# A change to a kernel

A Trainium2 kernel in raw Bass for eight cores. Each change is traced through the code before it is run; then its result is given, and at the end why.

## The inputs

From the reference program:

~~~python
D_MODEL = 1024
BATCH = 8
SEQ = 2048
DEPTH = 1
D_MIX = D_MODEL
N_DN_HEADS = 4
DN_HEAD_DIM = 128
D_DN = N_DN_HEADS * DN_HEAD_DIM
D_SC = D_MIX - D_DN
DN_CONV = 4
SC_CONV = 3
CHUNK = 64
D_FF = 4 * D_MODEL
EPS = 1e-6
D_IN = 4 * D_DN + 2 * N_DN_HEADS + 3 * D_SC
SPLIT_OFFSETS = (3 * D_DN, 4 * D_DN, 4 * D_DN + N_DN_HEADS, 4 * D_DN + 2 * N_DN_HEADS,
                 4 * D_DN + 2 * N_DN_HEADS + D_SC, 4 * D_DN + 2 * N_DN_HEADS + 2 * D_SC)
def setup_inputs(seed: int = 0) -> dict:
    key = jax.random.key(seed)
    ks = jax.random.split(key, 20)
    L, D = DEPTH, D_MODEL
    def nrm(k, shape, scale):
        return jax.random.normal(k, shape, jnp.float32) * scale
    def gain(k, shape):
        return 1.0 + 0.02 * jax.random.normal(k, shape, jnp.float32)
    dt = jnp.exp(jax.random.uniform(ks[9], (L, N_DN_HEADS), jnp.float32,
                                    float(np.log(1e-3)), float(np.log(1e-1))))
    return {
        "x": jax.random.normal(ks[0], (BATCH, SEQ, D), jnp.float32),
        "c": jax.random.normal(ks[1], (BATCH, D), jnp.float32),
        "w_ada": nrm(ks[2], (L, D, 6 * D), 0.5 * D ** -0.5),
        "b_ada": nrm(ks[3], (L, 6 * D), 0.01),
        "pre_mix_norm_w": gain(ks[4], (L, D)),
        "post_mix_norm_w": gain(ks[5], (L, D)),
        "w_in": nrm(ks[6], (L, D, D_IN), D ** -0.5),
        "dn_conv_w": nrm(ks[7], (L, DN_CONV, 3 * D_DN), DN_CONV ** -0.5),
        "dn_a_log": jnp.log(jax.random.uniform(ks[8], (L, N_DN_HEADS), jnp.float32, 1.0, 16.0)),
        "dn_dt_bias": dt + jnp.log(-jnp.expm1(-dt)),
        "dn_norm_w": gain(ks[10], (L, DN_HEAD_DIM)),
        "sc_conv_w": nrm(ks[11], (L, SC_CONV, D_SC), SC_CONV ** -0.5),
        "w_out": nrm(ks[12], (L, D_MIX, D), D_MIX ** -0.5),
        "pre_ffn_norm_w": gain(ks[13], (L, D)),
        "post_ffn_norm_w": gain(ks[14], (L, D)),
        "w_ff1": nrm(ks[15], (L, D, D_FF), D ** -0.5),
        "w_ff2": nrm(ks[16], (L, D_FF, D), D_FF ** -0.5),
    }
~~~

## The kernel

This version passes the check below. Parts that the changes do not touch are left out, as marked.

~~~python
import contextlib
import numpy as np
import ml_dtypes
import concourse.bass as bass
import concourse.mybir as mybir
from concourse.bass_utils import run_bass_kernel_spmd
F32 = mybir.dt.float32
BF16 = mybir.dt.bfloat16
ALU = mybir.AluOpType
AF = mybir.ActivationFunctionType
NCORES = 8
SEQ = 2048
D = 1024
DIN = 3592
NH = 4
DH = 128
DFF = 4096
EPS = 1e-6
NT = SEQ // 128
GT = 4
NGR = NT // GT
GTOK = GT * 128
NEG = -1e9
WIN_C0 = [0, 512, 1024, 1536, 2056, 2568, 3080]
WIN_Q, WIN_Z, WIN_B, WIN_C, WIN_H = 0, 3, 4, 5, 6
GATE_C0 = 2048
TB = 2
NG = NT // TB
NHS = 8
NBLK = NG * 4
NPRE = 4
NACC = 3
DN_STEPS = 25
def v4(ap):
    return ap.rearrange("p (h n) -> p h n", h=4)
def bc_inner(col4):
    return col4.unsqueeze(2).to_broadcast([128, 4, 128])
def bc_mid(m):
    return m.unsqueeze(1).to_broadcast([128, 4, 128])
class Ticks:
    def __init__(self):
        self.parts = [{}, {}, {}]
        self.now = 0
        self.small = set()
    def room(self, lag):
        while any(self.now + lag + d in self.small for d in (-1, 0, 1)):
            lag += 1
        self.small.add(self.now + lag)
        return lag
    def put(self, part, lag, step):
        self.parts[part].setdefault(self.now + lag, []).append(step)
    def listed(self):
        end = max(max(p) for p in self.parts if p) + 1
        return [s for n in range(end) for p in self.parts for s in p.get(n, [])]
def spread(items, a, b):
    return [(a + (b - a) * (i + 0.5) / len(items), it) for i, it in enumerate(items)]
def order_a():
    tk = Ticks()
    def half(kind, idx, part, second):
        tk.put(0, 0, (kind, idx, part, second))
        if not second:
            return
        if kind == "q":
            g, c = idx // 12, idx % 12
            tk.put(1, 0, ("q", idx, 0, 2))
            for j in range(3):
                tk.put(1, 1 + j, ("q", idx, 0, 3 + j))
            tk.put(1, 4, ("q", idx, 0, 6))
            tk.put(1, 5, ("q", idx, 0, 7))
            if c < 8 and c % 2 == 1:
                tk.put(1, 6, ("ssq", g * 4 + c // 2, 0, 0))
                tk.put(1, tk.room(7), ("ssq", g * 4 + c // 2, 0, 1))
            if c == 7:
                for k in range(3):
                    tk.put(1, 10 + k, ("gb", g, 0, k))
                lag = tk.room(13)
                for k in range(3):
                    tk.put(1, lag + k, ("gb", g, 0, 3 + k))
        elif kind == "z":
            tk.put(1, 0, ("z", idx, 0, 2))
            tk.put(1, 0, ("z", idx, 0, 3))
        elif kind == "sc":
            tk.put(1, 0, ("sc", idx, part, 2))
            if part == 1:
                for j in range(3):
                    tk.put(1, 1 + j, ("sc", idx, 1, 3 + j))
        elif kind == "op":
            tk.put(1, 0, ("op", idx, part, 2))
            tk.put(1, 1, ("op", idx, part, 3))
    def ln_group(g, at, gap):
        for p in range(2):
            t0 = g * GT + 2 * p
            base = at + p * 4 * gap
            for a in range(2):
                for k in range(3):
                    tk.put(1, base + a * gap + k, ("ln", t0 + a, 0, k))
            tk.put(1, base + 2 * gap + 2, ("ht", t0 // 2, 0, 0))
            tk.put(0, base + 2 * gap + 3, ("ht", t0 // 2, 0, 1))
    def place(t, k):
        if t == NT - 3:
            return t * DN_STEPS / 2.0 + k * 0.72
        if t == NT - 1:
            return t * DN_STEPS / 2.0 - 6.5 + k * 0.8
        return t * DN_STEPS / 2.0 + k
    delta = sorted([(place(t, k), t, k) for t in range(NT) for k in range(DN_STEPS)])
    ln_group(0, 0, 3)
    tk.now += 22
    at, ready, cur, since = 0, [], None, 0
    for r in range(NGR + 1):
        more = r < NGR
        tk.now += 1
        units = []
        if more:
            tk.put(0, 0, ("gates", r, 0, 0))
            tk.small.add(tk.now)
            units += spread([("q", r * 12 + c, 0) for c in range(12)], 0, 0.85)
        if r > 0:
            ss = []
            for i in range(4 * r - 4, 4 * r):
                ss += [("sc", i, 0), ("sc", i, 1), ("z", i, 0), ("sc", i, 2)]
            units += spread(ss, 0, 0.9)
        units = [it for _, it in sorted(units)]
        if r + 1 < NGR:
            ln_group(r + 1, 2, 6 if r > 0 else 3)
        ada = [("ada", j, 0, 0) for j in range(4, 12)] if r == 1 else []
        side = [[("lnb", t, 0, k)] for t in range(TB) for k in range(7)] if not more else []
        if side:
            side.append([("lnb", t, 0, 7) for t in range(TB)] + [("h2", 0, 0, 0)])
        n_dn = 0 if r == 0 else len([d for d in delta if d[0] < r * 50 or not more])
        n_tick = 2 * (len(units) + (8 if r > 1 else 2))
        start, t0 = at, tk.now
        while units or cur or at < n_dn or ada or side or (ready and not more):
            n = tk.now - t0
            if cur:
                half(*cur, 1)
                cur = None
            else:
                late = any(u[0] == "sc" for u in units)
                due = [x for x in ready if x[0] <= tk.now and not (x[1][1] // GT == r - 1 and (late or r == 1))]
                if due and (not units or since >= 3) and not any(tk.now + d in tk.small for d in range(3)):
                    cur, since = due[0][1], 0
                    ready.remove(due[0])
                elif units:
                    cur, since = units.pop(0), since + 1
                if cur:
                    half(*cur, 0)
            if ada and n % 7 == 4:
                tk.put(1, tk.room(0), ada.pop(0))
            if side and n >= 6 and not (units and side[0][0][1] > 0):
                for step in side.pop(0):
                    tk.put(1, 0, step)
            want = 2 * (n + 1) if not more else (n + 1) * (n_dn - start) // n_tick
            left = 2
            while at < n_dn and at - start < want and left > 0:
                _, t, k = delta[at]
                tk.put(2, 0, ("dn", t, 0, k))
                at += 1
                left -= 1
                if k == DN_STEPS - 1:
                    ready += [(tk.now + 3, ("op", t, nh)) for nh in range(2)]
            tk.now += 1
        if r == 0:
            tk.now += 8
    return tk.listed()
def order_b():
    out = []
    side_ln = [[("lnb", t, 0, k) for t in range(g * TB, g * TB + TB) for k in range(8)] + [("h2", g, 0, 0)] for g in range(NG)]
    out += [("ff1", 0, p, 0) for p in range(NHS // 2)]
    for b in range(NBLK):
        g = b // 4
        if b + 1 < NBLK:
            out += [("ff1", b + 1, p, 0) for p in range(NHS // 2)]
        for u in range(4):
            out.append(("ff2", b, u, 0))
            if b % 4 == 3 and u % 2 == 1:
                out += [("epi", g, u // 2, k) for k in range(5)]
            elif b % 4 < 3 and g + 1 < NG and not (b % 4 == 0 and u < 2):
                out += side_ln[g + 1][:2]
                side_ln[g + 1] = side_ln[g + 1][2:]
    assert not any(side_ln[1:])
    return out
OA = order_a()
OB = order_b()
RING = {}
for _s in OA:
    if (_s[0] in ("q", "z", "sc", "op") and _s[3] == 0) or _s[0] in ("gates", "ada") or (_s[0] == "ssq" and _s[3] == 1) or (_s[0] == "gb" and _s[3] == 3):
        RING[_s[:3]] = 4 + len(RING)
RING_USER = {n: key for key, n in RING.items()}
RING_DONE = {}
for _s in OA:
    if _s[:3] in RING and not (_s[0] in ("q", "z", "sc", "op") and _s[3] != 1) and not (_s[0] == "ssq" and _s[3] != 1) and not (_s[0] == "gb" and _s[3] != 3):
        RING_DONE[_s[:3]] = 5 + len(RING_DONE)
assert len(RING_DONE) == len(RING)
PRE_USE = {}
for _s in OA:
    if (_s[0] in ("q", "z") and _s[3] == 2) or (_s[0] == "sc" and _s[2:] == (0, 2)):
        PRE_USE[_s[:2]] = len(PRE_USE)
PRE_USER = {n: key for key, n in PRE_USE.items()}
ACC_USE = {}
for _s in OA:
    if (_s[0] == "q" and _s[3] == 2) or (_s[0] == "sc" and _s[2:] == (1, 3)):
        ACC_USE[_s[:2]] = len(ACC_USE)
ACC_USER = {n: key for key, n in ACC_USE.items()}
T0_USE = [(_s[0], _s[1]) for _s in OA if (_s[0] == "ht" and _s[3] == 0) or (_s[0] == "dn" and _s[3] == 24) or (_s[0] == "lnb" and _s[3] == 7 and _s[1] % 2 == 0)]
T1_USE = [(_s[0], _s[1]) for _s in OA if (_s[0] == "ht" and _s[3] == 0) or (_s[0] == "dn" and _s[3] == 2) or (_s[0] == "lnb" and _s[3] == 7 and _s[1] % 2 == 0)]
SM_AT = {}
for _s in OA:
    if _s[0] == "gates" or (_s[0] == "ssq" and _s[3] == 1) or (_s[0] == "gb" and _s[3] == 3):
        SM_AT[_s[:2]] = len(SM_AT) + 1
PE_MARKS = ["gr", "tr", "mk", "kk", "qk", "x0"]
for _k in range(1, 7):
    PE_MARKS += ["y%d" % _k] + (["x%d" % _k] if _k < 6 else []) + ["w%d" % _k]
PE_MARKS += ["s1", "pr", "o", "s3", "tro"]
ACT_MARKS = ["egr", "DT", "X0"]
for _k in range(1, 7):
    ACT_MARKS += (["X%d" % _k] if _k < 6 else []) + ["W%d" % _k]
ACT_MARKS += ["vn", "sq", "Sb", "oc"]
DVE_MARKS = ["vk", "qke", "BT", "att", "W0"] + ["Y%d" % _k for _k in range(1, 7)] + ["r", "S", "ov", "on", "onz"]
POOL_MARKS = ["grep", "dg", "pw"]
PE_AT = {m: i + 1 for i, m in enumerate(PE_MARKS)}
ACT_AT = {m: i + 1 for i, m in enumerate(ACT_MARKS)}
DVE_AT = {m: i + 1 for i, m in enumerate(DVE_MARKS)}
POOL_AT = {m: i + 1 for i, m in enumerate(POOL_MARKS)}
PD_FILLS = ["gr", "kk", "qk", "x0"]
for _k in range(1, 7):
    PD_FILLS += ["y%d" % _k] + (["x%d" % _k] if _k < 6 else []) + ["w%d" % _k]
PD_FILLS += ["s1", "pr", "o", "s3"]
PD_FREED = {"gr": ("act", "DT"), "kk": ("dve", "BT"), "qk": ("dve", "att"), "x0": ("act", "X0"),
            "s1": ("dve", "r"), "pr": ("act", "vn"), "o": ("dve", "on"), "s3": ("dve", "S")}
for _k in range(1, 7):
    PD_FREED.update({"y%d" % _k: ("dve", "Y%d" % _k), "x%d" % _k: ("act", "X%d" % _k), "w%d" % _k: ("act", "W%d" % _k)})
PD_NO = {m: i for i, m in enumerate(PD_FILLS)}
FF_AT = [("sc", NT - GT, 0, 2), ("z", NT - GT, 0, 2), [s for s in OA if s[0] == "sc" and s[2:] == (2, 2)][-1], ("dn", NT - 1, 0, 8)]
def build_program():
    nc = bass.Bass("TRN2", target_bir_lowering=False)
    def din(name, shape, dt=F32):
        return nc.dram_tensor(name, list(shape), dt, kind="ExternalInput").ap()
    x_d = din("x", [SEQ, D])
    ccol_d = din("ccol", [128, 8])
    wada_d = din("w_ada", [D, 6 * D]).rearrange("(kc p) n -> p kc n", p=128)
    badac_d = din("b_ada_col", [128, 6, 8])
    bada_d = din("b_ada", [6 * D])
    wprec_d = din("w_pre_col", [128, 8])
    wpreffnc_d = din("w_preffn_col", [128, 8])
    wpost_d = din("w_post", [D])
    wpostffn_d = din("w_postffn", [D])
    win_d = din("w_in", [D, DIN]).rearrange("(kc p) n -> p kc n", p=128)
    cw_d = din("dn_conv_col", [128, 12, 4])
    alog_d = din("dn_a_log", [NH])
    dtb_d = din("dn_dt_bias", [NH])
    nw_d = din("dn_norm_w", [DH]).rearrange("(p o) -> p o", o=1)
    scw_d = din("sc_conv_col", [128, 4, 3])
    wout_d = din("w_out", [D, D]).rearrange("(kc p) n -> p kc n", p=128)
    wff1_d = din("w_ff1", [D, DFF]).rearrange("(kc p) n -> p kc n", p=128)
    wff2_d = din("w_ff2", [DFF, D]).rearrange("(fc p) n -> p fc n", p=128)
    identb_d = din("ident_bf", [128, 128], BF16)
    tri_d = din("tri", [128, 128])
    masks_d = din("masks", [128, 8, 128], BF16)
    out_d = nc.dram_tensor("out", [SEQ, D], F32, kind="ExternalOutput").ap()
    st = contextlib.ExitStack()
    with st:
        TOTAL = 212736
        arena_t = st.enter_context(nc.sbuf_tensor("arena", [128, TOTAL // 2], BF16))
        class Arena:
            def __init__(self, base, size):
                self.base, self.size, self.cur = base, size, 0
            def alloc(self, nbytes, dt=BF16):
                nbytes = (nbytes + 15) // 16 * 16
                assert self.cur + nbytes <= self.size, (self.cur, nbytes, self.size)
                off = self.base + self.cur
                self.cur += nbytes
                ap = arena_t[:, off // 2:(off + nbytes) // 2]
                return ap.bitcast(F32) if dt == F32 else ap
        P_SZ, R1_SZ, R3_SZ, A_SZ = 16 * 1024, 64 * 1024, 34 * 1024, 64 * 1024
        BS_SZ = TOTAL - (P_SZ + R1_SZ + R3_SZ + A_SZ)
        R1_BASE, R3_BASE, A_BASE, BS_BASE = P_SZ, P_SZ + R1_SZ, P_SZ + R1_SZ + R3_SZ, P_SZ + R1_SZ + R3_SZ + A_SZ
        AP_ = Arena(0, P_SZ)
        R1 = arena_t[:, R1_BASE // 2:R3_BASE // 2]
        R3 = arena_t[:, R3_BASE // 2:A_BASE // 2]
        RA = arena_t[:, A_BASE // 2:BS_BASE // 2]
        WIN_BYTES = 8 * DIN * 2
        A1t = Arena(R1_BASE + WIN_BYTES, R1_SZ - WIN_BYTES)
        AA = Arena(A_BASE, A_SZ)
# ... lines 284 to 286 left out
        pbanks = [st.enter_context(nc.psum_tensor("pb%d" % i, [128, 512], F32)) for i in range(6)]
        pbanks = [t[:, :] for t in pbanks]
        ptbs = [st.enter_context(nc.psum_tensor("ptb%d" % i, [128, 1024], BF16)) for i in range(2)]
        ptbs = [t[:, :] for t in ptbs]
        PD = [pbanks[2:4], pbanks[4:6]]
# ... lines 292 to 326 left out
        hT3 = AA.alloc(8 * GTOK * 2).rearrange("p (k n) -> p k n", k=8)
        hTs = [ocatT[:, :, (g + 1) * GTOK:(g + 2) * GTOK] for g in range(NGR - 1)] + [hT3]
        wst2 = [hT3, wout_r[:, 4096:8192].rearrange("p (k n) -> p k n", k=8)]
        xin2 = wout_r[:, 2048:4096].bitcast(F32)
        PREB = (GTOK + 3) * 4
        PRE = [AA.alloc(PREB, F32) for _ in range(2)]
        ACC = [AA.alloc(GTOK * 4, F32) for _ in range(2)]
        late_r = AA.alloc(12 * GTOK * 2)
        qkvT.append(late_r.rearrange("p (c n) -> p c n", c=12))
        Sst = AA.alloc(2048, F32)
        XN = [ABt.alloc(2048) for _ in range(2)]
        xin = ABt.alloc(4096, F32)
        PRE.append(ABt.alloc(PREB, F32))
        PRE.append(A1t.alloc(PREB, F32))
        ACC.append(A1t.alloc(GTOK * 4, F32))
        SQ_r = A1t.alloc(2 * GTOK * 2)
        SQ = SQ_r.rearrange("p (c n) -> p c n", c=2)
        gx, ax, ss = A1t.alloc(128, F32), A1t.alloc(128, F32), A1t.alloc(128, F32)
        Lk, GG = A1t.alloc(64, F32), A1t.alloc(128, F32)
        class Group:
            def __init__(self):
                self.gl, self.vks = ABs.alloc(128, F32), ABs.alloc(128, F32)
                self.bd, self.egl, self.qeps = ABs.alloc(64, F32), ABs.alloc(64, F32), ABs.alloc(64, F32)
        GRP = [Group(), Group()]
        halo = ABs.alloc(12 * 3 * 4, F32).rearrange("p (c j) -> p c j", c=12)
        halo2 = ABs.alloc(4 * 2 * 4, F32).rearrange("p (c j) -> p c j", c=4)
        SCOL = [ABs.alloc(16, F32) for _ in range(4)]
        class Set:
            def __init__(self, ar, ay):
# ... lines 356 to 367 left out
                self.oc = ABs.alloc(48, F32)
        set_base = A_BASE + AA.cur
        DNS = [Set(AA, AA), Set(AA, A1t)]
        XE = [late_r[:, i * 2048:(i + 1) * 2048].bitcast(F32) for i in range(3)]
        XE += [Arena(set_base + i * 4096, 4096).alloc(4096, F32) for i in range(5)]
        assert set_base + 5 * 4096 <= A_BASE + AA.cur
        def x_of(t):
            return XE[t] if t < 8 else xin2 if t in (9, 11) else xin
# ... lines 376 to 378 left out
        XB = [None, None, AB2.alloc(4096, F32), AB2.alloc(4096, F32)]
        hidT = [AB2.alloc(NHS * TB * 128 * 2).rearrange("p (k n) -> p k n", k=NHS) for _ in range(2)]
        XB[0], XB[1] = AB2.alloc(4096, F32), AB2.alloc(4096, F32)
        RT = [AB2.alloc(2048, F32) for _ in range(2)]
        BCL = [ABs.alloc(16, F32) for _ in range(2)]
        BCE = [ABs.alloc(16, F32) for _ in range(2)]
        XN2 = [SQ_r, ACC[2].bitcast(BF16), early.bitcast(BF16)]
        ETM = [crep_r.bitcast(F32), masks_r.bitcast(F32)]
        def xn2_of(t):
            return XN2[min(t, 2)]
        def sem(name):
            return st.enter_context(nc.semaphore(name))
# ... lines 391 to 427 left out
        sc_tap = sem("sc_tap")
# ... lines 429 to 451 left out
        ADA_POS = {0: 1, 1: 0, 3: 3, 4: 2}
        ADA_INC = {0: 1, 1: 2, 2: 2, 3: 1, 4: 2, 5: 2}
        ada_after = np.cumsum([ADA_INC[j // 2] for j in range(12)]).tolist()
        BST_USE = {j: i for i, j in enumerate([4, 5, 10, 11])}
        GBP, GBA = 11, 6
        def ring_done(kind, idx, part):
            return RING_DONE[(kind, idx, part)]
        def ring_bank(kind, idx, part):
            return pbanks[RING[(kind, idx, part)] % 2]
        def pre_of(kind, idx):
            return PRE[PRE_USE[(kind, idx)] % NPRE]
        def acc_of(kind, idx):
            return ACC[ACC_USE[(kind, idx)] % NACC]
        def mark(sems, table, size, t, m):
            return sems[t % 2], t // 2 * size + table[m]
        def pe_mark(t, m):
            return mark(d_pe, PE_AT, len(PE_MARKS), t, m)
        def act_mark(t, m):
            return mark(d_act, ACT_AT, len(ACT_MARKS), t, m)
        def dve_mark(t, m):
            return mark(d_dve, DVE_AT, len(DVE_MARKS), t, m)
        def pool_mark(t, m):
            return mark(d_pool, POOL_AT, len(POOL_MARKS), t, m)
        def set_bank(t, m):
            return PD[t % 2][(t // 2 * len(PD_FILLS) + PD_NO[m]) % 2]
        def x_landed(eng, t):
            if t < 8:
                eng.wait_ge(xe_in[t // 2], 32)
            elif t in (9, 11):
                eng.wait_ge(xin_in[1], 16 * (t // 2 - 3))
            else:
                eng.wait_ge(xin_in[0], 16 * (t // 2 - 3 if t < 12 else t - 9))
        def heads():
            return [slice(h * 128, (h + 1) * 128) for h in range(NH)]
# ... lines 486 to 498 left out
        def acc_free(eng, kind, idx):
            n = ACC_USE[(kind, idx)]
            if n < NACC:
                return
            was, j = ACC_USER[n - NACC]
            if was == "q":
                eng.wait_ge(qk_dve, j + 1)
            else:
                eng.wait_ge(sc_dve, j + 1)
        def old_group(eng, g, m):
            if g >= 2:
                for t in (4 * (g - 2) + 2, 4 * (g - 2) + 3):
                    eng.wait_ge(*dve_mark(t, m))
        def pe_program(pe):
            def fill(kind, idx, part):
                n = RING[(kind, idx, part)]
                if n - 2 < 4:
                    pe.wait_ge(ada_dve, ada_after[n - 2])
                    return pbanks[n % 2]
                was, j, at = RING_USER[n - 2]
                if was == "q":
                    pe.wait_ge(tap_act, j + 1)
                elif was == "z":
                    pe.wait_ge(zg_dve, j + 1)
                elif was == "sc":
                    pe.wait_ge((sc_act, sc_ch, sc_dve)[at], j + 1)
                elif was == "op":
                    pe.wait_ge(yo_dve, 2 * j + at + 1)
                elif was == "ada":
                    pe.wait_ge(ada_dve, ada_after[j])
                else:
                    pe.wait_ge(sm_act, SM_AT[(was, j)])
                return pbanks[n % 2]
            def ada(j, ps):
                stg = wst[j] if j < 4 else wst2[j % 2]
                if j < 4:
# ... lines 535 to 546 left out
            def t_free(uses, n, act_side):
                if n == 0:
                    return
                was, j = uses[n - 1]
                if was == "ht":
                    pe.wait_ge(hT_act if act_side else hT_dve, 4 * (j + 1))
                elif was == "dn":
                    pe.wait_ge(*(act_mark(j, "oc") if act_side else dve_mark(j, "vk")))
                else:
                    pe.wait_ge(h2_act if act_side else h2_dve, 4)
            def lnb(t):
                pe.wait_ge(lb_act, 2 * t + 2)
                if t >= 2:
                    pe.wait_ge(h2_act, 4 * (t // 2))
                    pe.wait_ge(h2_dve, 4 * (t // 2))
                elif t == 0:
                    t_free(T0_USE, T0_USE.index(("lnb", 0)), True)
                    t_free(T1_USE, T1_USE.index(("lnb", 0)), False)
                for kc in range(8):
                    at = (kc % 4) * 256 + t % 2 * 128
                    i = pe.transpose(ptbs[kc // 4][:, at:at + 128], xn2_of(t)[:, kc * 128:(kc + 1) * 128], ident)
                i.then_inc(lb_pe, 1)
            pe.wait_ge(cact_dve, 13)
            for j in range(4):
                if j >= 2:
                    pe.wait_ge(ada_dve, ada_after[j - 2])
                ada(j, pbanks[j % 2])
            for kind, idx, part, step in OA:
                if kind == "ht" and step == 0:
                    if idx == 0:
                        pe.wait_ge(const_in[0], 16)
                    pe.wait_ge(ln_act, 4 * idx + 4)
                    t_free(T0_USE, T0_USE.index(("ht", idx)), True)
                    t_free(T1_USE, T1_USE.index(("ht", idx)), False)
                    for a in range(2):
                        for kc in range(8):
                            at = (kc % 4) * 256 + a * 128
                            i = pe.transpose(ptbs[kc // 4][:, at:at + 128], XN[a][:, kc * 128:(kc + 1) * 128], ident)
                    i.then_inc(ht_pe, 1)
                elif kind == "gates":
# ... lines 587 to 590 left out
                    ps = fill(kind, idx, part)
                    for t in range(GT):
                        for kc in range(8):
                            i = pe.matmul(ps[:, t * 8:t * 8 + 8], lhsT=hTs[idx][:, kc, t * 128:(t + 1) * 128], rhs=wgate_s[:, kc, :], start=(kc == 0), stop=(kc == 7))
                    i.then_inc(ring_pe, 1)
                elif kind in ("q", "z", "sc") and step < 2:
                    if kind == "q":
                        g, c, sl = idx // 12, idx % 4, idx % 12 // 4
                    elif kind == "z":
                        g, c, sl = idx // GT, idx % GT, WIN_Z
                    else:
                        g, c, sl = idx // 4, idx % 4, (WIN_C, WIN_H, WIN_B)[part]
# ... lines 603 to 613 left out
                elif kind == "op" and step < 2:
                    if step == 0:
                        if idx == 0:
                            pe.wait_ge(wout_rdy, 2)
                        pe.wait_ge(*act_mark(idx, "oc"))
                        pe.wait_ge(sc_dve, 4 * (idx // GT + 1))
                        fill(kind, idx, part)
                    ps = ring_bank(kind, idx, part)
# ... lines 622 to 625 left out
                elif kind == "ssq" and step == 1:
                    pe.wait_ge(sq_dve, idx + 1)
                    ps = fill(kind, idx, part)
                    for j in range(2):
                        for t in range(GT):
                            i = pe.matmul(ps[:, j * 4 + t:j * 4 + t + 1], lhsT=SQ[:, j, t * 128:(t + 1) * 128], rhs=onesb[:, 0:1])
                    i.then_inc(ring_pe, 1)
                elif kind == "gb" and step == 3:
# ... lines 634 to 637 left out
                    pe.matmul(ps[:, 16:32], lhsT=onesf, rhs=g4).then_inc(ring_pe, 1)
                elif kind == "ada":
                    ada(idx, fill(kind, idx, part))
                elif kind == "lnb" and step == 7:
                    lnb(idx)
                elif kind == "dn":
                    t, g = idx, idx // GT
                    B, inc = DNS[t % 2], d_pe[t % 2]
                    qkv = qkvT[g % 2]
                    cols = slice(t % GT * 128, (t % GT + 1) * 128)
                    def bank(m):
                        n = t // 2 * len(PD_FILLS) + PD_NO[m]
                        if n >= 2:
                            r0, was = divmod(n - 2, len(PD_FILLS))
                            eng, at = PD_FREED[PD_FILLS[was]]
                            pe.wait_ge(*(act_mark if eng == "act" else dve_mark)(2 * r0 + t % 2, at))
                        elif t < 2:
                            pe.wait_ge(ada_dve, ada_after[3])
                        return set_bank(t, m)
# ... lines 657 to 746 left out
            for kind, i0, i1, i2 in OB:
                if kind == "lnb" and i2 == 7:
                    lnb(i0)
                elif kind == "ff1":
# ... lines 751 to 758 left out
                    if n < 2:
                        pe.wait_ge(yo_dve, 2 * NT)
                    else:
                        pe.wait_ge(relu_act, n - 1)
# ... lines 763 to 788 left out
        def act_program(act):
# ... lines 790 to 793 left out
            def lnb(t, k):
                xb, xn2 = XB[t % 4], xn2_of(t)
                bc = BCL[t % 2]
                if k == 4:
                    act.wait_ge(lb_dve, 5 * t + 5)
                    act.activation(out=xn2, in_=xb, func=AF.Square, accum_out=bc[:, 2:3]).then_inc(lb_act, 1)
                elif k == 6:
                    act.wait_ge(lb_pool, 4 * t + 4)
                    act.activation(out=xn2, in_=xb, func=AF.Identity, scale=bc[:, 3:4]).then_inc(lb_act, 1)
            def h2(g):
                act.wait_ge(lb_pe, TB * (g + 1))
                for kc in range(4):
                    act.activation(out=yT[:, kc, g * 256:(g + 1) * 256], in_=ptbs[0][:, kc * 256:(kc + 1) * 256], func=AF.Identity,
                                   bias=modc[:, 3, kc:kc + 1], scale=modc[:, 2, kc:kc + 1]).then_inc(h2_act, 1)
            for kind, idx, part, step in OA:
# ... lines 809 to 847 left out
                elif kind == "ssq" and step == 1:
                    b = idx % 4
                    act.wait_ge(ring_pe, ring_done(kind, idx, part))
                    if idx >= 4:
                        act.wait_ge(gb_pool, GBP * (idx // 4 - 1) + 9)
                    act.copy(out=ss[:, b * 8:b * 8 + 8], in_=ring_bank(kind, idx, part)[:, 0:8]).then_inc(sm_act, 1)
                elif kind == "gb":
                    G = GRP[idx % 2]
                    if step == 1:
# ... lines 857 to 860 left out
                        act.wait_ge(sm_act, SM_AT[("ssq", 4 * idx + 3)])
                        act.activation(out=Lk.rearrange("p (t h) -> p t h", t=4), in_=ss[:, 16:32].rearrange("p (h t) -> p t h", t=4), func=AF.Ln, bias=EPS).then_inc(gb_act, 1)
                        act.wait_ge(gb_act, GBA * idx + 3)
                        old_group(act, idx, "ov")
# ... lines 865 to 898 left out
                elif kind == "dn":
                    t, g = idx, idx // GT
                    B, G, inc = DNS[t % 2], GRP[g % 2], d_act[t % 2]
                    if step == 1:
                        act.wait_ge(*pe_mark(t, "gr"))
                        act.activation(out=B.egr, in_=set_bank(t, "gr"), func=AF.Exp).then_inc(inc, 1)
                    elif step == 3:
                        act.wait_ge(*pe_mark(t, "mk"))
                        act.wait_ge(gb_pool, GBP * g + 10)
                        for h, hs in enumerate(heads()):
                            c = t % GT * 4 + h
                            i = act.activation(out=B.DT[:, hs], in_=set_bank(t, "gr")[:, hs], func=AF.Exp, bias=G.bd[:, c:c + 1])
                        i.then_inc(inc, 1)
# ... lines 912 to 955 left out
        def dve_program(dve):
# ... lines 957 to 972 left out
            dve.tensor_scalar(out=cwt, in0=cwt, scalar1=0.5, scalar2=None, op0=ALU.mult).then_inc(cact_dve, 1)
            def ada(j, ps):
                vec, half = j // 2, j % 2
                had = ada_after[j] - ADA_INC[vec]
                dve.wait_ge(ring_pe, j + 1 if j < 4 else ring_done("ada", j, 0))
                if vec in (2, 5):
                    Gs = (Gm if vec == 2 else Gf)[:, half * 512:(half + 1) * 512]
# ... lines 980 to 996 left out
            def lnb(t, k):
# ... lines 998 to 1004 left out
                elif k in (2, 3):
                    nh = k - 2
                    hs = slice(nh * 512, (nh + 1) * 512)
                    if nh == 0:
                        dve.wait_ge(lb_pool, 4 * t + 2)
                        if t == 1:
                            dve.wait_ge(sc_dve, 4 * NGR)
                        elif t >= 3:
                            dve.wait_ge(lb_pe, t)
# ... lines 1014 to 1020 left out
            def h2(g):
                dve.wait_ge(lb_pe, TB * (g + 1))
                for kc in range(4, 8):
                    dve.tensor_scalar(out=yT[:, kc, g * 256:(g + 1) * 256], in0=ptbs[1][:, (kc - 4) * 256:(kc - 3) * 256],
                                      scalar1=modc[:, 2, kc:kc + 1], scalar2=modc[:, 3, kc:kc + 1], op0=ALU.mult, op1=ALU.add).then_inc(h2_dve, 1)
            for j in range(4):
                ada(j, pbanks[j % 2])
            for kind, idx, part, step in OA:
                if kind == "ht" and step == 1:
                    g = idx // 2
# ... lines 1031 to 1077 left out
                            dve.tensor_tensor(out=pre[:, 3:3 + GTOK], in0=ring_bank("sc", idx, 1), in1=pre[:, 3:3 + GTOK], op=ALU.mult).then_inc(sc_ch, 1)
# ... lines 1079 to 1090 left out
                        dve.tensor_tensor(out=ocatT[:, 4 + c, g * GTOK:(g + 1) * GTOK], in0=ring_bank("sc", idx, 2), in1=acc_of("sc", idx), op=ALU.mult).then_inc(sc_dve, 1)
                elif kind == "op":
# ... lines 1093 to 1097 left out
                    elif step == 3:
                        u = 2 * idx + part
                        dve.wait_ge(yo_act, u + 1)
                        dve.tensor_copy(out=yT[:, part * 4:(part + 1) * 4, idx * 128:(idx + 1) * 128], in_=v4(ring_bank("op", idx, part))).then_inc(yo_dve, 1)
                elif kind == "ada":
                    ada(idx, ring_bank("ada", idx, 0))
                elif kind == "lnb":
                    lnb(idx, step)
                elif kind == "h2":
                    h2(idx)
                elif kind == "dn":
                    t, g = idx, idx // GT
                    B, G, inc = DNS[t % 2], GRP[g % 2], d_dve[t % 2]
                    qkv = qkvT[g % 2]
                    cols = slice(t % GT * 128, (t % GT + 1) * 128)
                    if step == 2:
                        dve.wait_ge(*pe_mark(t, "tr"))
                        dve.wait_ge(gb_act, GBA * (g + 1))
                        dve.tensor_tensor(out=B.vk.rearrange("p (c n) -> p c n", c=8), in0=ptbs[1].rearrange("p (c n) -> p c n", c=8),
                                          in1=G.vks[:, t % GT * 8:t % GT * 8 + 8].unsqueeze(2).to_broadcast([128, 8, 128]), op=ALU.mult).then_inc(inc, 1)
                    elif step == 3:
                        dve.wait_ge(*act_mark(t, "egr"))
# ... lines 1120 to 1143 left out
                    elif step == 21:
# ... lines 1145 to 1150 left out
                        for h, hs in enumerate(heads()):
                            c = t % GT * 4 + h
                            i = dve.scalar_tensor_tensor(out=Sst[:, hs], in0=Sst[:, hs], scalar=G.egl[:, c:c + 1], in1=set_bank(t, "s3")[:, hs], op0=ALU.mult, op1=ALU.add)
                        i.then_inc(inc, 1)
                    elif step == 22:
                        dve.wait_ge(*act_mark(t, "sq"))
                        dve.wait_ge(gb_pool, GBP * (g + 1))
                        dve.scalar_tensor_tensor(out=B.oc[:, 4:8], in0=B.oc[:, 0:4], scalar=1.0 / DH, in1=G.qeps[:, t % GT * 4:t % GT * 4 + 4], op0=ALU.mult, op1=ALU.add).then_inc(inc, 1)
                    elif step == 23:
                        dve.wait_ge(*pool_mark(t, "pw"))
# ... lines 1161 to 1193 left out
        def pool_program(pool):
# ... lines 1195 to 1216 left out
            def root(out, in_, scale, shift, done, before):
                pool.tensor_scalar(out=out, in0=in_, scalar1=scale, scalar2=shift, op0=ALU.mult, op1=ALU.add).then_inc(done, 1)
                pool.wait_ge(done, before + 1)
                pool.tensor_tensor(out=out, in0=out, in1=nhalf[:, 0:1], op=ALU.pow).then_inc(done, 1)
            def lnb(t, k):
                bc = BCL[t % 2]
                if k == 1:
                    pool.wait_ge(lb_dve, 5 * t + 1)
                    root(bc[:, 1:2], bc[:, 0:1], 1.0 / D, EPS, lb_pool, 4 * t)
                elif k == 5:
                    pool.wait_ge(lb_act, 2 * t + 1)
                    root(bc[:, 3:4], bc[:, 2:3], 1.0 / D, EPS, lb_pool, 4 * t + 2)
            def load_ff1(i):
                pool.dma_start(out=ff1_s[i], in_=wff1_d[:, :, i * 512:(i + 1) * 512]).then_inc(ff1_in[i], 16)
            def load_ff2(i):
                pool.dma_start(out=ff2_s[:, i * 4:(i + 1) * 4, :], in_=wff2_d[:, i * 4:(i + 1) * 4, :]).then_inc(ff2_in[i], 16)
            for kind, idx, part, step in OA:
# ... lines 1234 to 1252 left out
                    pool.tensor_copy(out=pre_of("sc", idx)[:, 1:3], in_=halo2[:, c, :]).then_inc(pre2_head, 1)
# ... lines 1254 to 1256 left out
                    pool.tensor_copy(out=halo2[:, idx % 4, :], in_=pre_of("sc", idx)[:, GTOK + 1:GTOK + 3]).then_inc(halo2_saved, 1)
                elif kind == "gb":
                    G = GRP[idx % 2]
# ... lines 1260 to 1262 left out
                    if step == 0:
# ... lines 1264 to 1269 left out
                        pool.wait_ge(gb_pool, g0 + 2)
                        pool.tensor_scalar(out=ax, in0=gx, scalar1=-1.0, scalar2=0.0, op0=ALU.mult, op1=ALU.max).then_inc(gb_pool, 1)
                        pool.wait_ge(gb_pool, g0 + 3)
                        pool.tensor_scalar(out=gx, in0=gx, scalar1=0.0, scalar2=None, op0=ALU.max).then_inc(gb_pool, 1)
                        pool.wait_ge(gb_pool, g0 + 4)
                        pool.tensor_tensor(out=ax, in0=ax, in1=gx, op=ALU.add).then_inc(gb_pool, 1)
                    elif step == 2:
# ... lines 1277 to 1282 left out
                        pool.wait_ge(sm_act, SM_AT[("ssq", 4 * idx + 3)])
                        pool.tensor_scalar(out=G.qeps.rearrange("p (t h) -> p t h", t=4), in0=ss[:, 0:16].rearrange("p (h t) -> p t h", t=4),
                                           scalar1=EPS * DH, scalar2=EPS * EPS * DH, op0=ALU.mult, op1=ALU.add).then_inc(gb_pool, 1)
                        pool.wait_ge(gb_act, GBA * idx + 4)
                        pool.wait_ge(gb_pool, g0 + 7)
                        pool.tensor_tensor(out=G.bd.rearrange("p (t h) -> p t h", t=4), in0=s8[:, :, 4:8], in1=Lk.rearrange("p (t h) -> p t h", t=4), op=ALU.subtract).then_inc(gb_pool, 1)
                    elif step == 4:
# ... lines 1290 to 1292 left out
                        pool.wait_ge(gb_pool, g0 + 10)
                        pool.tensor_tensor(out=Lk, in0=G.bd, in1=GG[:, 16:32], op=ALU.add).then_inc(gb_pool, 1)
                elif kind == "ada":
                    if idx < 10:
                        pool.wait_ge(ring_pe, ring_done("ada", idx, 0))
                        pool.dma_start(out=wst2[idx % 2], in_=wada_d[:, :, (idx + 2) * 512:(idx + 3) * 512]).then_inc(wst2_in[idx % 2], 16)
                    elif idx == 11:
                        pool.wait_ge(ada_dve, ada_after[11])
                        pool.wait_ge(ln_act, 2 * 12)
                        for i in range(2):
                            pool.dma_start(out=wout_s[:, :, i * 512:(i + 1) * 512], in_=wout_d[:, :, i * 512:(i + 1) * 512]).then_inc(wout_in[i], 16)
                elif kind == "lnb":
                    lnb(idx, step)
                elif kind == "dn":
                    t, g = idx, idx // GT
                    B, G, inc = DNS[t % 2], GRP[g % 2], d_pool[t % 2]
                    if step == 0:
                        pool.wait_ge(gb_pool, GBP * g + 7)
                        if t >= 2:
                            pool.wait_ge(*pe_mark(t - 2, "s3"))
                        else:
                            pool.wait_ge(ln_act, 2 * 8)
                        pool.tensor_copy(out=v4(B.grep), in_=bc_inner(G.gl[:, t % GT * 8:t % GT * 8 + 4])).then_inc(inc, 1)
                    elif step == 4:
                        pool.wait_ge(*dve_mark(t, "BT"))
                        pool.affine_select(out=v4(B.BT), in_=v4(B.BT), pattern=[[0, 4], [1, 128]], compare_op=ALU.not_equal, fill=-1.0, base=0, channel_multiplier=-1).then_inc(inc, 1)
                    elif step == 22:
                        pool.wait_ge(*dve_mark(t, "ov"))
                        pool.tensor_tensor(out=B.oc[:, 8:12], in0=B.oc[:, 4:8], in1=nhalf, op=ALU.pow).then_inc(inc, 1)
                if (kind, idx, part, step) == FF_AT[0]:
                    pool.wait_ge(ring_pe, ring_done("q", 12 * NGR - 1, 0))
                    for i in range(3):
                        load_ff1(i)
                elif (kind, idx, part, step) == FF_AT[1]:
                    for t in range(NT - 8, NT - 4):
                        pool.wait_ge(*pe_mark(t, "qk"))
                        pool.wait_ge(*dve_mark(t, "qke"))
                    load_ff2(0)
                elif (kind, idx, part, step) == FF_AT[2]:
                    pool.wait_ge(sc_dve, 4 * NGR)
                    pool.wait_ge(zg_dve, NT)
                    pool.wait_ge(halo2_saved, 4 * NGR)
                    load_ff1(3)
                    load_ff2(1)
                    load_ff1(4)
                    load_ff1(5)
                    load_ff2(2)
                    load_ff1(6)
                elif (kind, idx, part, step) == FF_AT[3]:
                    for t in range(NT - 4, NT):
                        pool.wait_ge(*pe_mark(t, "qk"))
                        pool.wait_ge(*dve_mark(t, "qke"))
                    load_ff2(3)
            for t in (NT - 2, NT - 1):
                pool.wait_ge(*dve_mark(t, "onz"))
                pool.wait_ge(*act_mark(t, "oc"))
            pool.wait_ge(lb_pe, TB)
            load_ff1(7)
            for i in range(4, 8):
                load_ff2(i)
            for kind, i0, i1, i2 in OB:
                if kind == "lnb":
                    lnb(i0, i2)
                elif kind == "epi" and i2 == 2:
                    t = i0 * TB + i1
                    bc = BCE[t % 2]
                    pool.wait_ge(ep_dve, 5 * t + 1)
                    root(bc[:, 3:4], bc[:, 2:3], 1.0 / D, EPS, ep_pool, 2 * t)
        def sp_program(sp):
            loads = [(ident, identb_d), (tri, tri_d), (masks, masks_d), (nwc, nw_d), (dtb, dtb_d.partition_broadcast(128)),
                     (alog, alog_d.partition_broadcast(128)), (ccol, ccol_d), (cwt, cw_d), (scwt, scw_d), (badac, badac_d), (wnc[:, 0, :], wprec_d), (wnc[:, 1, :], wpreffnc_d)]
            def load_x(t, signal):
                sp.dma_start(out=x_of(t), in_=x_d[t * 128:(t + 1) * 128, :]).then_inc(signal, 16)
            for i in (6, 5, 9, 10, 11, 0):
                sp.dma_start(out=loads[i][0], in_=loads[i][1]).then_inc(const_in[i], 16)
            for t in range(4):
                load_x(t, xe_in[t // 2])
            for i in (7, 4, 1, 3, 8, 2):
                sp.dma_start(out=loads[i][0], in_=loads[i][1]).then_inc(const_in[i], 16)
            for t in range(4, 8):
                load_x(t, xe_in[t // 2])
            load_x(8, xin_in[0])
            load_x(9, xin_in[1])
            def load_b(j):
                vec, half = j // 2, j % 2
                cols = slice(half * 512, (half + 1) * 512)
                sp.dma_start(out=(Gm if vec == 2 else Gf)[:, cols], in_=bada_d[j * 512:(j + 1) * 512].partition_broadcast(128)).then_inc(bst_in[0], 16)
                sp.dma_start(out=bst, in_=(wpost_d if vec == 2 else wpostffn_d)[cols].partition_broadcast(128)).then_inc(bst_in[1], 16)
            for kind, idx, part, step in OA:
                if kind == "ln" and step == 0:
                    if idx == 3:
                        load_b(4)
                    if idx >= 10:
                        sp.wait_ge(ln_act, 2 * (idx if idx >= 13 else idx - 1))
                        load_x(idx, xin_in[1 if idx == 11 else 0])
                elif kind == "ada" and idx in (4, 5, 10):
                    sp.wait_ge(ada_dve, ada_after[idx])
                    load_b({4: 5, 5: 10, 10: 11}[idx])
            sp.wait_ge(ln_act, 2 * NT)
            sp.wait_ge(ht_pe, NT // 2)
            for t in range(4):
                if t == 2:
                    sp.wait_ge(ring_pe, ring_done("op", NT - 1, 1))
                sp.dma_start(out=XB[t], in_=x_d[t * 128:(t + 1) * 128, :]).then_inc(xb_in[t], 16)
            for t in range(NT):
                sp.wait_ge(ep_dve, 5 * (t + 1))
                sp.dma_start(out=out_d[t * 128:(t + 1) * 128, :], in_=XB[t % 4]).then_inc(out_done[t % 4], 16)
                if t + 4 < NT:
                    sp.wait_ge(out_done[t % 4], 16 * (t // 4 + 1))
                    sp.dma_start(out=XB[t % 4], in_=x_d[(t + 4) * 128:(t + 5) * 128, :]).then_inc(xb_in[t % 4], 16)
            for i in range(4):
                sp.wait_ge(out_done[i], 16 * (NT // 4))
        with nc.Block() as block:
            block.tensor(pe_program)
# ... lines 1407 to 1424 left out
def make_in_maps(x, c, w_ada, b_ada, pre_mix_norm_w, post_mix_norm_w, w_in, dn_conv_w, dn_a_log, dn_dt_bias,
# ... lines 1426 to 1442 left out
    for b in range(NCORES):
        m = dict(shared)
        m["x"] = x[b]
        m["ccol"] = f(c[b].reshape(8, 128).T)
        maps.append(m)
    return maps
def kernel(**inputs):
    nc = build_program()
    in_maps = make_in_maps(**inputs)
    res = run_bass_kernel_spmd(nc, in_maps, core_ids=list(range(NCORES)))
    return np.stack([np.asarray(r["out"], dtype=np.float32) for r in res.results], axis=0)
~~~

## The check

Each version is built for the chip and then run in the instruction-level simulator with its race detector on. The run must end, and the outputs must be finite and agree with the reference within bounds. A version can fail by a data race, a semaphore race, a deadlock, NaN or inf, wrong values, a read of memory that it has not written, or a refusal by the build. The simulator fills memory that was never written with NaN and refuses most reads of bytes that still belong to an earlier tile.

## Change 1, to the kernel above

~~~diff
--- before.py
+++ after.py
@@ -31,6 +31,8 @@
 NPRE = 4
 NACC = 3
 DN_STEPS = 25
+GATE_STEP = 23
+START = 0.6
 def v4(ap):
     return ap.rearrange("p (h n) -> p h n", h=4)
 def bc_inner(col4):
@@ -56,6 +58,7 @@
     return [(a + (b - a) * (i + 0.5) / len(items), it) for i, it in enumerate(items)]
 def order_a():
     tk = Ticks()
+    group_at, gate_at, conv_at = {}, {}, {}
     def half(kind, idx, part, second):
         tk.put(0, 0, (kind, idx, part, second))
         if not second:
@@ -67,6 +70,7 @@
                 tk.put(1, 1 + j, ("q", idx, 0, 3 + j))
             tk.put(1, 4, ("q", idx, 0, 6))
             tk.put(1, 5, ("q", idx, 0, 7))
+            group_at[g] = max(group_at.get(g, 0), tk.now + 5)
             if c < 8 and c % 2 == 1:
                 tk.put(1, 6, ("ssq", g * 4 + c // 2, 0, 0))
                 tk.put(1, tk.room(7), ("ssq", g * 4 + c // 2, 0, 1))
@@ -76,11 +80,14 @@
                 lag = tk.room(13)
                 for k in range(3):
                     tk.put(1, lag + k, ("gb", g, 0, 3 + k))
+                group_at[g] = max(group_at[g], tk.now + lag + 2)
         elif kind == "z":
             tk.put(1, 0, ("z", idx, 0, 2))
             tk.put(1, 0, ("z", idx, 0, 3))
+            gate_at[idx] = tk.now
         elif kind == "sc":
             tk.put(1, 0, ("sc", idx, part, 2))
+            conv_at[(idx, part)] = tk.now
             if part == 1:
                 for j in range(3):
                     tk.put(1, 1 + j, ("sc", idx, 1, 3 + j))
@@ -113,12 +120,10 @@
         if more:
             tk.put(0, 0, ("gates", r, 0, 0))
             tk.small.add(tk.now)
-            units += spread([("q", r * 12 + c, 0) for c in range(12)], 0, 0.85)
+            units += spread([("q", r * 12 + c, 0) for c in range(12)], 0, 0.5)
         if r > 0:
-            ss = []
-            for i in range(4 * r - 4, 4 * r):
-                ss += [("sc", i, 0), ("sc", i, 1), ("z", i, 0), ("sc", i, 2)]
-            units += spread(ss, 0, 0.9)
+            units += spread([("z", i, 0) for i in range(4 * r - 4, 4 * r)], 0, 0.7)
+            units += spread([("sc", i, p) for i in range(4 * r - 4, 4 * r) for p in range(3)], 0.15, 1)
         units = [it for _, it in sorted(units)]
         if r + 1 < NGR:
             ln_group(r + 1, 2, 6 if r > 0 else 3)
@@ -126,22 +131,23 @@
         side = [[("lnb", t, 0, k)] for t in range(TB) for k in range(7)] if not more else []
         if side:
             side.append([("lnb", t, 0, 7) for t in range(TB)] + [("h2", 0, 0, 0)])
-        n_dn = 0 if r == 0 else len([d for d in delta if d[0] < r * 50 or not more])
-        n_tick = 2 * (len(units) + (8 if r > 1 else 2))
-        start, t0 = at, tk.now
-        while units or cur or at < n_dn or ada or side or (ready and not more):
+        n_tick = 2 * (len(units) + (8 if r > 1 else 2)) if r > 0 else 44
+        t0 = tk.now
+        while units or cur or ada or side or (more and tk.now - t0 < n_tick) or (not more and (ready or at < len(delta))):
             n = tk.now - t0
             if cur:
                 half(*cur, 1)
                 cur = None
             else:
-                late = any(u[0] == "sc" for u in units)
-                due = [x for x in ready if x[0] <= tk.now and not (x[1][1] // GT == r - 1 and (late or r == 1))]
+                due = [x for x in ready if x[0] <= tk.now and r > 1 and conv_at.get((x[1][1] // GT * 4 + 3, 2), tk.now) < tk.now]
                 if due and (not units or since >= 3) and not any(tk.now + d in tk.small for d in range(3)):
                     cur, since = due[0][1], 0
                     ready.remove(due[0])
-                elif units:
-                    cur, since = units.pop(0), since + 1
+                else:
+                    can = [u for u in units if u[0] != "sc" or u[2] < 2 or conv_at.get((u[1], 1), tk.now) + 2 <= tk.now]
+                    if can:
+                        cur, since = can[0], since + 1
+                        units.remove(cur)
                 if cur:
                     half(*cur, 0)
             if ada and n % 7 == 4:
@@ -149,18 +155,18 @@
             if side and n >= 6 and not (units and side[0][0][1] > 0):
                 for step in side.pop(0):
                     tk.put(1, 0, step)
-            want = 2 * (n + 1) if not more else (n + 1) * (n_dn - start) // n_tick
+            aim = 50 * (r - START) + 50.0 * (n + 1) / n_tick if more else 999
             left = 2
-            while at < n_dn and at - start < want and left > 0:
+            while at < len(delta) and delta[at][0] < aim and left > 0:
                 _, t, k = delta[at]
+                if group_at.get(t // GT, tk.now) >= tk.now or (k == GATE_STEP and gate_at.get(t, tk.now) >= tk.now):
+                    break
                 tk.put(2, 0, ("dn", t, 0, k))
                 at += 1
                 left -= 1
                 if k == DN_STEPS - 1:
                     ready += [(tk.now + 3, ("op", t, nh)) for nh in range(2)]
             tk.now += 1
-        if r == 0:
-            tk.now += 8
     return tk.listed()
 def order_b():
     out = []
@@ -230,7 +236,8 @@
 for _k in range(1, 7):
     PD_FREED.update({"y%d" % _k: ("dve", "Y%d" % _k), "x%d" % _k: ("act", "X%d" % _k), "w%d" % _k: ("act", "W%d" % _k)})
 PD_NO = {m: i for i, m in enumerate(PD_FILLS)}
-FF_AT = [("sc", NT - GT, 0, 2), ("z", NT - GT, 0, 2), [s for s in OA if s[0] == "sc" and s[2:] == (2, 2)][-1], ("dn", NT - 1, 0, 8)]
+FF_AT = [("q", 12 * NGR - 1, 0, 2), ("z", NT - GT, 0, 2), [s for s in OA if s[0] == "sc" and s[2:] == (2, 2)][-1]]
+FF_AT.append(max(FF_AT[2], ("dn", NT - 1, 0, 8), key=OA.index))
 def build_program():
     nc = bass.Bass("TRN2", target_bir_lowering=False)
     def din(name, shape, dt=F32):
@@ -1323,12 +1330,12 @@
                     pool.wait_ge(ring_pe, ring_done("q", 12 * NGR - 1, 0))
                     for i in range(3):
                         load_ff1(i)
-                elif (kind, idx, part, step) == FF_AT[1]:
+                if (kind, idx, part, step) == FF_AT[1]:
                     for t in range(NT - 8, NT - 4):
                         pool.wait_ge(*pe_mark(t, "qk"))
                         pool.wait_ge(*dve_mark(t, "qke"))
                     load_ff2(0)
-                elif (kind, idx, part, step) == FF_AT[2]:
+                if (kind, idx, part, step) == FF_AT[2]:
                     pool.wait_ge(sc_dve, 4 * NGR)
                     pool.wait_ge(zg_dve, NT)
                     pool.wait_ge(halo2_saved, 4 * NGR)
@@ -1338,7 +1345,7 @@
                     load_ff1(5)
                     load_ff2(2)
                     load_ff1(6)
-                elif (kind, idx, part, step) == FF_AT[3]:
+                if (kind, idx, part, step) == FF_AT[3]:
                     for t in range(NT - 4, NT):
                         pool.wait_ge(*pe_mark(t, "qk"))
                         pool.wait_ge(*dve_mark(t, "qke"))
~~~

### Trace

1. Hunks, in order.
 - `GATE_STEP`, `START` added; `group_at`, `gate_at`, `conv_at` record ticks.
 - q, z and sc units get new spacing, with z separated from sc.
 - Round length, the `op` test and the choice of unit (`can`) change. No buffer moves.
 - `dn` emission follows `aim`, may enter the current group, and is cut by a `break` under two conditions. This touches the PD banks, `ptbs`, `qkvT`, `GRP`, `ocatT`.
 - `FF_AT[0]` and `FF_AT[3]` move; pool's `elif` becomes `if`.

2. Counters. `RING`, `RING_DONE`, `PRE_USE`, `ACC_USE`, `T0_USE`, `T1_USE` and `SM_AT` are rebuilt from the new `OA`. Waits such as `sc_dve, j + 1` need ascending order inside a kind. `can[0]` may skip only an sc part 2 whose `conv_at` is too fresh. Parts 0, 1 and 2 of each sc still come in index order, as do q and z. The counts hold; what remains is deadlock and aliasing.

3. Round 0 by hand. `gates` is at n=0 and q11's second half at n=23. `group_at[0]` = max(23+5, 15+13+2) = 30, so `dn` starts at n=31, two steps a tick, to n=43. It ends with tile 0 k18 and tile 1 k6. Could tile 0 overwrite x tiles still in `XE`? Pool waits `ln_act, 2 * 8` before `B.grep`. `ln_group(1, 2, 3)` lists its last ln by about n=20, so the wait is met from earlier entries.

4. Unit order in round 1 by position: q0 q1 z0 q2 q3 s0 q4 q5 s1 z1 q6 q7 s2 q8 q9 s3 q10 z2 s4 q11 s5 s6 z3 s7 then the rest, two ticks each (s0, s1, s2 are the three parts of sc 0). s7 ends at n=47, so s8 is not yet allowed at 48 (47+2 > 48). s9 runs first, then s8, s10, one idle tick, and s11 at 55-56. `n_tick` is 60, so the round closes on time.

5. PRE, four slots. Uses run q0 q1 z0 q2 q3 s0 q4 q5 z1 q6. q6 takes s0's slot. s1 ends at n=17 and its last listed conv step is at n=20; q6 step 2 is at n=21. `pre_free` is left out, but the last printed user is listed earlier. Later reuses: (2,0) after (1,1) has finished, with a similar margin. No cycle appears.

6. ACC, three slots. q8 takes sc 0's slot; `acc_free` waits `sc_dve, j + 1`, given by s2 at n=25, before q8 at n=27. sc 3's use at n=54 takes sc 1's slot, released by s5 at n=41. In the next round q1 and q2 take the slots of sc 2 and sc 3, both released by n=56. Ops do not reorder units that matter here.

7. Can sc part 2 be listed ahead of its own conv? Its first half is at conv+2 or later, so step 2 is at conv+3 or later. The last conv step is put at lag 3, earlier in the same list. DVE meets them in order.

8. The sharp suspicion: `ht` step 0 is part 1 of tick T and its evacuation is part 0 of T+1, while `dn` is part 2 of T. A `dn` step 2 in tick T would make DVE wait for `tr`, with PE waiting `hT_dve` for an evacuation later on DVE. Step 24 has the same danger through ACT and `ptbs[0]`. PE's `dn` lines are left out, but the use lists point to those steps. Does any `ht` share a tick with step 2 or 24?
 - Round 0: the `ht`s come before n=31.
 - Rounds 1 and 2: `ht` at n=16 and n=40 (2+12+2, and 24 later).

9. Round 1. `aim` = 20 + 50(n+1)/60. Steps at 19 to 22.5 go at n=0..3; tile 0 k23 waits for z0 (n=5) and goes at n=6, k24 at n=7, tile 2 k2 at n=10. At n=16 the positions are 33 and 33.5: tile 2 k8 and tile 1 k21, harmless. Tile 1 k23 waits for z1 (n=19): n=20, k24 at n=21. Tile 3 k2 is at n=24. Tile 2 k23 waits for z2 (n=35): n=36, k24 at n=37. Then position 50 is group 1, with `group_at[1]` at least 39+5=44, so nothing is emitted at n=40. From n=45 to 59 the steps 50 to 64.5 go out.

10. Round 2. `n_tick` = 72, `aim` = 70 + 50(n+1)/72. Start is 65. The gates small at n=0 bars an op there; at n=2 an op fits, q1 4-5, z4 6-7. Tile 4 k23 (73) at n=8 is then allowed. At n=16: 81 and 81.5, tile 6 k6 and tile 5 k19. At n=40 `aim` is 98.47, so tile 6 k24 (99) cannot be listed; tile 7 k2 (89.5) goes by about n=30 even after z5's delay, since z5 is done well before n=36. No collision. Round 3 has no `ht`; in round 4 lnb 7 and `h2` share part 1, ahead of `dn`.

11. `ocatT`. `hTs[g]` is `ocatT` group g+1, read by z and sc of group g in round g+1. Does `dn` of group g+1 write it too soon? In round r `aim` tops near 50r+20, and step 24 of tile 4r is at 50r+24, so it falls in the next round. An overrun would need about six ticks; the eight budgeted ops and one idle tick do not give that. PE issues those matmuls before that `dn`, and the Trainium skill's TensorE page states that MATMULs complete in program order, so a wait on the later transpose covers them.

12. `qkvT` and `GRP`. q of group g overwrites group g-2. Tile 7's early reads are near 93, before round 3; group 0 ends at 61.5 in round 1. `old_group` waits on `ov` (step 22) of tiles at most 109.5, before the gb of round 3. `group_at` holds group g's `dn` until the q and gb steps put so far are listed.

13. `op`: `conv_at[(4g+3, 2)] < tk.now` puts PE's `sc_dve` wait after its producer, and `r > 1` puts it after all ada. The `small` test still keeps op away from small ring users, so the bank two back is evacuated by an earlier entry.

14. `FF_AT`. Entry 0 waits q 47's `ring_pe`, listed just before. Entry 1 comes early in round 4; tiles 8 to 11 have `qk` and `qke` by about 143, before group 3. Entry 2 follows the last z, the last sc and the last conv steps, so `zg_dve, NT` and `halo2_saved` are satisfiable. `max(..., key=OA.index)` keeps load 3 behind it, and `if` serves equal entries.

15. Forecast: no fault was found. The riskiest point is tick 40 of round 2, where tile 6 k24 misses the `ht` by one tick, closed by `delta[at][0] < aim`. Hidden PE and ACT `dn` lines and `pre_free` leave some doubt. A pass is expected, deadlock being the likeliest alternative.

Verdict before the run: it passes the check (chance of passing: 80 in 100).

### Result

The version passed the check.

## Why change 1 passed

A near version failed with a data race:

~~~text
RaceCondition: Single-core race (core 0)
WRITE(arena) without proper synchronization with prior op WRITE(arena) that updates ff2_in3 to 16, but this WRITE only waited on ff2_in3 >= 0. The prior op is SDMA packets on SWDGE queue 0 (qPoolDynamic) engines 0,1,2,3,4,5,6,7,8,9,10,11,12,13,14,15 (#26 on engine 0).
Prior Instruction I-13975 :  PL DMACopy out=[dt.bfloat16@arena_set+70656:[[106368, 128], [1024, 4], [1, 1024]]] in=[dt.float32@w_ff2_set+1572864:[[1024, 128], [131072, 4], [1, 1024]]] queue=qPoolDynamic mode=Copy oob_is_err=True cce_op=AluOpType.bypass single_packet=False ant_dge_precooked=False  update:S[ff2_in3]+=16
[cut]
~~~

From that version to this one:

~~~diff
--- before.py
+++ after.py
@@ -237,5 +237,6 @@
     PD_FREED.update({"y%d" % _k: ("dve", "Y%d" % _k), "x%d" % _k: ("act", "X%d" % _k), "w%d" % _k: ("act", "W%d" % _k)})
 PD_NO = {m: i for i, m in enumerate(PD_FILLS)}
-FF_AT = [("q", 12 * NGR - 1, 0, 2), ("z", NT - GT, 0, 2), [s for s in OA if s[0] == "sc" and s[2:] == (2, 2)][-1], ("dn", NT - 1, 0, 8)]
+FF_AT = [("q", 12 * NGR - 1, 0, 2), ("z", NT - GT, 0, 2), [s for s in OA if s[0] == "sc" and s[2:] == (2, 2)][-1]]
+FF_AT.append(max(FF_AT[2], ("dn", NT - 1, 0, 8), key=OA.index))
 def build_program():
     nc = bass.Bass("TRN2", target_bir_lowering=False)
@@ -1330,10 +1331,10 @@
                     for i in range(3):
                         load_ff1(i)
-                elif (kind, idx, part, step) == FF_AT[1]:
+                if (kind, idx, part, step) == FF_AT[1]:
                     for t in range(NT - 8, NT - 4):
                         pool.wait_ge(*pe_mark(t, "qk"))
                         pool.wait_ge(*dve_mark(t, "qke"))
                     load_ff2(0)
-                elif (kind, idx, part, step) == FF_AT[2]:
+                if (kind, idx, part, step) == FF_AT[2]:
                     pool.wait_ge(sc_dve, 4 * NGR)
                     pool.wait_ge(zg_dve, NT)
@@ -1345,5 +1346,5 @@
                     load_ff2(2)
                     load_ff1(6)
-                elif (kind, idx, part, step) == FF_AT[3]:
+                if (kind, idx, part, step) == FF_AT[3]:
                     for t in range(NT - 4, NT):
                         pool.wait_ge(*pe_mark(t, "qk"))
~~~

The easiest break is the Pool load of `ff2_s` chunk 3. With `START` and the new `aim`, round 3 may emit positions up to about 170, but `group_at[3]` holds group 3 past tile 12 step 1 until n=57, and two steps a tick then reach only about position 165. About 52 steps remain through tile 15 step 8. At two a tick, that step falls near n=25 of round 4. The 16 z and sc units alone take 32 ticks, so the last sc is later.

The near version fixes `FF_AT[3]` at `("dn", NT - 1, 0, 8)` and so lists `load_ff2(3)` before the branch that waits `sc_dve, 4 * NGR`, `zg_dve, NT` and `halo2_saved, 4 * NGR`. Its message fits: the prior write updates `ff2_in3` and reads `w_ff2_set+1572864`, which is 12 × 128 × 1024, chunk 3. A later arena write waited only on `ff2_in3 >= 0`. That writer is cut; likely it is conv or PRE/ACC work of the last sc units, since the destination lies 24576 bytes into the `AA` region.

This version keeps `max(FF_AT[2], ..., key=OA.index)`, so the load follows those waits. The two entries then coincide, so `if` must replace the last `elif`; otherwise load 3 is never issued (not run). In the original kernel, slower pacing likely placed step 8 late enough, near n=41. The rule, from code and message: reused bytes may be loaded only after their last users.

On a chip. No chip run of this version is shown, and a pass in the simulator leaves that open.

The trace in hindsight. The forecast was right. Step 14 decided the point that the near version broke: `max(..., key=OA.index)` "keeps load 3 behind it", and `if` serves equal entries. It did not count that tile 15 step 8 now precedes the last sc, and step 15 instead ranked round 2 tick 40 as riskiest.

One statement is false: step 15 says that tile 6 k24 misses the `ht` of round 2 by one tick. By `aim` alone it could go at n=41, but with the ops counted z6 ends only at n=45, so `gate_at` holds k23 to n=46 and k24 to n=47; the margin is wider than stated and the verdict is unaffected. The recounted ticks, slots and positions of steps 3 to 10 agree with the code.

Steps 5, 8, 12 and 14 lean on left-out lines (`pre_free`, PE's `dn` lines, the conv steps), and step 11 on an estimate of six ticks. The run settles those doubts for this schedule in the simulator, deadlock included.

To carry over. When a reschedule moves a trigger that used to come last, recompute where it falls against the branch holding the waits for the bytes it overwrites. If two triggers can then coincide, check that an `elif` chain does not skip one.
